# A change to a kernel

A Trainium2 kernel in raw Bass. Each change is traced through the code before it is run; then its result is given, and at the end why.

## The inputs

From the reference program:

~~~python
D_MODEL = 1024
BATCH = 1
SEQ = 256
DEPTH = 1
DEC_BATCH = 8
DEC_SEQ = 4
PAST_LEN = 2048
PAGE_SIZE = 128
D_MIX = D_MODEL
D_CONV = D_MIX // 2
D_POOL = D_MIX - D_CONV
CONV_HEADS = 8
CONV_W = 3
POOL_WINDOWS = (2, 4, 8, 16)
N_POOL_GROUPS = len(POOL_WINDOWS)
POOL_GROUP = D_POOL // N_POOL_GROUPS
POOL_BUF = max(POOL_WINDOWS) - 1
D_IN = 3 * D_CONV + D_POOL
N_EXPERTS = 32
TOP_K = 4
D_FF = D_MODEL
SWIGLU_LIMIT = 7.0
SWIGLU_ALPHA = 1.702
EPS = 1e-5
kernel_name = "hymba_conv_pool_moe_step"
_drawn_inputs = setup_inputs
def setup_inputs(seed: int = 0) -> dict:
    key = jax.random.key(seed)
    ks = jax.random.split(key, 20)
    f = jnp.float32
    n = lambda k, s, sc: jax.random.normal(k, s, f) * sc
    return {
        "x_prompt": n(ks[0], (BATCH, SEQ, D_MODEL), 1.0),
        "x_sample": n(ks[1], (DEC_BATCH, DEC_SEQ, D_MODEL), 1.0),
        "state_conv": n(ks[2], (DEPTH, DEC_BATCH, CONV_W - 1, D_CONV), 1.0),
        "state_pool": n(ks[3], (DEPTH, DEC_BATCH, POOL_BUF, D_POOL), 1.0),
        "norm_mix_g": 1.0 + n(ks[4], (DEPTH, D_MODEL), 0.01),
        "w_in": n(ks[5], (DEPTH, D_MODEL, D_IN), D_MODEL ** -0.5),
        "conv_w": n(ks[6], (DEPTH, CONV_W, D_CONV), CONV_W ** -0.5),
        "pool_w": n(ks[7], (DEPTH, N_POOL_GROUPS, POOL_GROUP, POOL_GROUP), POOL_GROUP ** -0.5),
        "pool_scale": 1.0 + n(ks[8], (DEPTH, D_POOL), 0.1),
        "w_out": n(ks[9], (DEPTH, D_MIX, D_MODEL), D_MIX ** -0.5),
        "norm_ffn_g": 1.0 + n(ks[10], (DEPTH, D_MODEL), 0.01),
        "router_w": n(ks[11], (DEPTH, D_MODEL, N_EXPERTS), D_MODEL ** -0.5),
        "router_b": n(ks[12], (DEPTH, N_EXPERTS), 0.01),
        "exp_w1": n(ks[13], (DEPTH, N_EXPERTS, D_MODEL, 2 * D_FF), D_MODEL ** -0.5),
        "exp_b1": n(ks[14], (DEPTH, N_EXPERTS, 2 * D_FF), 0.01),
        "exp_w2": n(ks[15], (DEPTH, N_EXPERTS, D_FF, D_MODEL), D_FF ** -0.5),
        "exp_b2": n(ks[16], (DEPTH, N_EXPERTS, D_MODEL), 0.01),
        "final_norm_g": 1.0 + n(ks[17], (D_MODEL,), 0.01),
    }
def setup_inputs(seed=0):
    import zlib
    import numpy as np
    out = dict(_drawn_inputs(seed))
    spreads = {}
    factors = {'router_b': 2.938, 'exp_b1': 8.0, 'exp_b2': 8.0, 'final_norm_g': 5.725}
    for name, (base, spread) in spreads.items():
        noise = np.random.default_rng([zlib.crc32(name.encode()), seed]).standard_normal(out[name].shape)
        drawn = base * np.exp(spread * noise) if base else spread * noise
        out[name] = __import__('jax').numpy.asarray(drawn.astype(out[name].dtype))
    for name, factor in factors.items():
        out[name] = (out[name] * factor).astype(out[name].dtype)
    return out
~~~

## The kernel

This version passes the check below. Parts that the changes do not touch are left out, as marked.

~~~python
from contextlib import ExitStack
import concourse.bass as bass
from concourse import mybir
F32 = mybir.dt.float32
F32R = mybir.dt.float32r
BF16 = mybir.dt.bfloat16
I32 = mybir.dt.int32
U32 = mybir.dt.uint32
ALU = mybir.AluOpType
ACT = mybir.ActivationFunctionType
AX = mybir.AxisListType
P = 128
# ... lines 13 to 19 left out
SLOTS = 64
# ... lines 21 to 25 left out
    def inc(self, instruction, by=1):
# ... lines 27 to 30 left out
def hybrid_moe_layer(nc, x_prompt, x_sample, state_conv, state_pool, norm_mix_g, w_in, conv_w,
# ... lines 32 to 37 left out
    T = NP + NS
    DC, DPL = state_conv.shape[3], state_pool.shape[3]
    CB, PB = state_conv.shape[2], state_pool.shape[2]
    E = router_w.shape[2]
# ... lines 42 to 47 left out
    PAIRS = E // 2
    HALF = PAIRS // 2
    ROUNDS = (T + SLOTS - 1) // SLOTS
# ... lines 51 to 58 left out
    with ctx:
# ... lines 60 to 67 left out
        rows_all = sb("rows_all", [P, 15, D])
# ... lines 69 to 91 left out
        before = sb("before", [P, P], F32R)
# ... lines 93 to 301 left out
        cache_ready = sem("cache_ready")
# ... lines 303 to 343 left out
        y_high_ready = sem("y_high_ready")
        y_low_ready = sem("y_low_ready")
# ... lines 346 to 356 left out
        def gather_order(h, b):
            return (0, 1) if isinstance(h, int) and h + b == 1 else (1, 0)
# ... lines 359 to 382 left out
        def reg(engine, value, top):
            return value if isinstance(value, int) else engine.snap(value, min_val=0, max_val=top)
        def more_rounds(engine):
            return engine.value_load(more_i[0:1, 0:1], min_val=0, max_val=ROUNDS - 1)
        def rounds_after_first(engine, more, run):
            with engine.If(more > 0):
                with engine.Fori(1, ROUNDS) as r:
# ... lines 390 to 395 left out
        def _(sp):
# ... lines 397 to 448 left out
            def load_held():
                rows = exp_w1[0][PAIRS * 2 - 4, 0:4 * P, :]
                nc.sync.dma_start(held[:], rows.rearrange("(p j) n -> p j n", j=4)[:, 0:2]).then_inc(held_landed, 16)
            def load_late():
                rows = exp_w1[0][PAIRS * 2 - 6, 0:4 * P, :]
                nc.sync.dma_start(late, rows.rearrange("(p j) n -> p j n", j=4)[:, 0:2]).then_inc(late_landed, 16)
            def load_late_half():
                rows = exp_w1[0][PAIRS * 2 - 6, 0:4 * P, :]
# ... lines 457 to 465 left out
            def load_period(h, b, pair, last=False, kept=False, half=False):
                first = 4 if b else -2
                for i in range(4):
                    sp.wait_ge(used, 12 * h + first + i - 3)
                    slot = (first + i) % UNITS
                    if last and i == 3:
                        load_w1(pair, i, slot, 0, 2, w1_half_landed)
                        load_w1(pair, i, slot, 2, 4)
                    elif half and i == 0:
                        load_behind_half(pair, slot)
                    else:
                        load_w1(pair, i, slot, first=2 if kept and i == 0 else 0)
                for i in range(2):
                    sp.wait_ge(used, 12 * h + first + 4 + i - 3)
                    slot = (first + 4 + i) % UNITS
                    if last:
                        load_w2_rows(pair - 1, i, slot, 0, 2, half_landed[slot])
                        load_w2_rows(pair - 1, i, slot, 2, 4, landed[slot])
                    else:
                        for e in range(2):
                            load_w2(pair - 1, i, e, slot)
            def load_second():
                sp.wait_ge(row_used, 1)
                load_w1(1, 0, 0, 0, 1, begun_landed[0])
                for i in range(2):
                    sp.wait_ge(half_used, i + 1)
                    load_w1(1, i, i, 0 if i else 1, 2, begun_landed[i])
                for i in range(2):
                    sp.wait_ge(used, i + 1)
                    load_w1(1, i, i, 2, 4)
                for i in range(2, 4):
                    sp.wait_ge(half_used, i + 1)
                    load_w1(1, i, i, 0, 2, begun_landed[i])
                    sp.wait_ge(used, i + 1)
                    load_w1(1, i, i, 2, 4)
                for i in range(2):
                    sp.wait_ge(half_used, 5 + i)
                    load_w2(0, i, 0, i)
                    sp.wait_ge(used, 5 + i)
                    load_w2(0, i, 1, i)
            def load_last(h):
                for i in range(2):
                    slot = (i - 2) % UNITS
                    sp.wait_ge(used, 12 * h - 2 + i - 3)
                    if i == 0:
                        load_w2_rows(PAIRS - 1, i, slot, 0, 2, half_landed[slot])
                        load_w2_rows(PAIRS - 1, i, slot, 2, 4, landed[slot])
                    else:
                        load_w2_rows(PAIRS - 1, i, slot, 0, 2, half_landed[slot])
                        load_w2_columns(PAIRS - 1, i, slot, 0, 2, 4, third_landed)
                        load_w2_columns(PAIRS - 1, i, slot, 1, 2, 4, landed[slot])
            def pairs(r):
                h0 = reg(nc.sync, r * HALF, ROUNDS * HALF)
                if not isinstance(r, int):
                    load_last(h0)
                    load_first(h0, 0)
                    load_late()
                    load_late_half()
                    load_held()
                if isinstance(r, int):
# ... lines 526 to 537 stand in the diff
                load_period(h7, 1, PAIRS - 1, last=True)
            def load_step(i, a):
                load_w1(0, i, i, 2 * a, 2 * a + 2, landed[i] if a else begun_landed[i])
            for i in range(2):
                for j in range(2):
                    sp.wait_ge(w_mix_used, KD * (2 * i + j + 1))
                    load_step(i, j)
            load_held()
            sp.wait_ge(z_conv_made, 1)
            load_late()
            sp.wait_ge(w_mix_used, IN_BLOCKS + KD)
            load_step(2, 1)
            sp.wait_ge(last_ready, 2)
            load_step(3, 0)
            sp.wait_ge(w_mix_used, IN_BLOCKS + KD + KC)
            load_w1(0, 2, 2, 0, 1, begun_landed[2])
            sp.wait_ge(w_mix_used, IN_BLOCKS + 2 * KD)
            load_w1(0, 2, 2, 1, 2, begun_landed[2])
            last_rows = exp_w1[0][1, 4 * P:8 * P, :].rearrange("(p j) n -> p (j n)", j=4)
            nc.sync.dma_start(ring_flat[:, 3, 7 * D:8 * D], last_rows[:, 7 * D:8 * D]).then_inc(quarter_landed, 16)
            sp.wait_ge(logit_parts_ready, 1)
            load_late_half()
            sp.wait_ge(x1_turned, 2 * NTILE + 1)
            nc.sync.dma_start(ring_flat[:, 3, 4 * D:7 * D], last_rows[:, 4 * D:7 * D]).then_inc(landed[3], 16)
            pairs(0)
            sp.wait_ge(counts_ready, 1)
            more = more_rounds(nc.sync)
            rounds_after_first(nc.sync, more, pairs)
            h8 = reg(nc.sync, more * HALF + HALF, ROUNDS * HALF)
            load_last(h8)
            sp.wait_ge(third_landed, 4 * h8)
            nc.sync.dma_start(gain_final, final_norm_g[None, :].to_broadcast([P, D])).then_inc(g_final_landed, 16)
            for t in range(2):
                sp.wait_ge(final_act, t + 1)
                sp.wait_ge(final_dve, t + 1)
                nc.sync.dma_start(y_prompt[0][t * P:(t + 1) * P, :], x_norm[:, t, :]).then_inc(stored, 16)
            sp.wait_ge(stored, 16 * 4)
            sp.wait_ge(cache_stored, 16 * 4)
        @block.tensor
        def _(pe):
# ... lines 578 to 599 left out
            for j in range(4):
# ... lines 601 to 603 left out
                elif j == 1:
# ... lines 605 to 608 left out
                for k in range(KD):
                    if j == 0 and k == 0:
                        pe.wait_ge(x_low_ready, 1)
                    elif j == 0:
# ... lines 613 to 752 left out
            def gather(h, b):
                pe.wait_ge(place_ready, 2 * h + b + 1)
                if isinstance(h, int) and h + b == 1:
# ... lines 756 to 772 left out
                       start=False, stop=True).then_inc(first_ready, 1)
            def gather_right():
                pe.wait_ge(first_read, 1)
                pe.wait_ge(place_right_ready, 1)
                pe.wait_ge(thirds_ready, NTILE)
                pe.wait_ge(middle_moved, 1)
                for k in range(4):
                    last = gather_block(1, k)
                last.then_inc(first_ready, KD - len(FIRST_BANKS))
            def turn_back(h, b):
                pe.wait_ge(gated_ready, 2 * h + b + 1)
                for t in range(NTILE):
                    last = nc.tensor.transpose(psum[:, 6, t * P:t * P + rows[t]], gated[0:rows[t], t],
                                               ident[0:rows[t], 0:rows[t]])
                last.then_inc(back_ready, 1)
            def turn_hidden(h, b, bank=6):
                for c in range(2):
                    pe.wait_ge(h_ready, 4 * h + 2 * b + c - 1)
                    for k in range(4):
                        last = nc.tensor.transpose(psum[:, bank + c, k * P:(k + 1) * P],
                                                   gate_act[:, c, k * P:(k + 1) * P], ident[:])
                    last.then_inc(h_t_ready, 1)
            def turn_caches():
                def turn(rows_out, columns):
                    return mm(rows_out, columns, ident[:], start=True, stop=True, skip_group_check=True)
                pe.wait_ge(last_ready, 2)
                for i in range(KC):
                    own = slice(i * P, (i + 1) * P)
                    turn(psum[0:CB, CACHE_BANK, own], u_first[:, i, :])
                    turn(psum[32:32 + NB * CB, CACHE_BANK, own], u_last[:, i, :])
                    turn(psum[64:64 + PB, CACHE_BANK, own], v_first[:, i, :])
                    last = turn(psum[96:96 + NS, CACHE_BANK, own], v_last[:, i, :])
                last.then_inc(cache_ready, 1)
            def first_product(h, b, i, j, first=False, split=False, kept=None, halves=False, half=None):
                kk, e = divmod(i, 2)
                at_unit = i if first else (4 if b else -2) + i
                slot = at_unit % UNITS
                direct = first and isinstance(h, int)
                own, own_landed, loads = kept or (None, None, 0)
                if j == 0:
                    if direct or (isinstance(h, int) and h + b == 1):
                        pe.wait_ge(begun_landed[slot], 16 * ((1, 3), (1, 2), (2, 3), (1, 2))[i][b])
                    if kept:
                        pe.wait_ge(own_landed, 2 * h + loads)
                if j == 2 and half is not None:
                    pe.wait_ge(late_half_landed, 2 * h + loads)
                if j == 0:
                    if halves:
                        pe.wait_ge(w1_half_landed, 2 * h + 2)
                if direct and (i, j) == (3, 3):
                    pe.wait_ge(quarter_landed, 16)
                if j == (2 if direct or kept or halves else 0):
                    pe.wait_ge(landed[slot], arrivals(h, at_unit))
                for g in range(2):
                    bank = 2 * g + e
                    if split and b == 0 and i == 1 and j == 0 and g == 1:
                        add_b1(h, b, (3,))
                    if split and b == 1 and i == 0 and j < 2 and g == 1 - j:
                        pe.wait_ge(h_ready, 1 + j)
                        add_b1(h, b, (2 + j,))
                    for c in range(2):
                        columns = slice((2 * g + c) * BANK, (2 * g + c + 1) * BANK)
                        if half is not None and j == 2 and g == 0:
                            weights = half[:, columns]
                        elif kept and j < 2:
                            weights = own[:, j, columns]
                        else:
                            weights = ring_w1[:, slot, j, columns]
                        last = mm(psum[c * SLOTS:(c + 1) * SLOTS, bank, :], gathered_t[:, 4 * kk + j, e, :], weights,
                                  start=False, stop=(kk == 1 and j == 3), skip_group_check=True)
                if j == 3:
                    last.then_inc(used, 1)
                elif direct and i + j == 0:
                    last.then_inc(row_used, 1)
                elif j == 1 and isinstance(h, int) and (direct or (h + b == 1 and i < 2)):
                    last.then_inc(half_used, 1)
            def second_product(h, b, at_unit, i):
                slot = at_unit % UNITS
                pe.wait_ge(h_t_read, 4 * h + 2 * b)
                pe.wait_ge(landed[slot], arrivals(h, at_unit))
                for j in range(4):
                    for c in range(YN):
                        for e in range(2):
                            last = mm(psum[e * SLOTS:(e + 1) * SLOTS, 4 + c, :], h_t[:, 4 * i + j, e, :],
                                      ring_w2[:, slot, e, j, c * BANK:(c + 1) * BANK],
                                      start=False, stop=(i == 1 and j == 3), skip_group_check=True)
                        if i == 1 and j == 3 and c < YN - 1:
                            last.then_inc(y_ready, 1)
                    if j == 3:
                        last.then_inc(used, 1)
            def half_product(h8, hidden, slot, i, a, y_bank):
                if a == 0:
                    pe.wait_ge(half_landed[slot], 4 * h8)
                else:
                    pe.wait_ge(landed[slot], 64 * h8)
                for j in (2 * a, 2 * a + 1):
                    for c in range(YN):
                        for e in range(2):
                            last = mm(psum[e * SLOTS:(e + 1) * SLOTS, y_bank + c, :], hidden[:, 4 * i + j, e, :],
                                      ring_w2[:, slot, e, j, c * BANK:(c + 1) * BANK],
                                      start=False, stop=(i == 1 and j == 3), skip_group_check=True)
                        if i == 1 and j == 3 and c < YN - 1:
                            last.then_inc(y_ready, 1)
                if a == 1:
                    last.then_inc(used, 1)
            def last_unit(h8):
                for c, j in [(c, j) for a in range(2) for c in range(YN) for j in (2 * a, 2 * a + 1)]:
                    if (c, j) == (0, 0):
                        pe.wait_ge(half_landed[3], 4 * h8)
                    if (c, j) == (0, 2):
                        pe.wait_ge(third_landed, 4 * h8)
                    if (c, j) == (1, 2):
                        pe.wait_ge(landed[3], 64 * h8)
                    for e in range(2):
                        last = mm(psum[e * SLOTS:(e + 1) * SLOTS, c, :], h_t_last[:, 4 + j, e, :],
                                  ring_w2[:, 3, e, j, c * BANK:(c + 1) * BANK],
                                  start=False, stop=(j == 3), skip_group_check=True)
                    if j == 3:
                        last.then_inc(y_ready if c == 0 else used, 1)
            def return_part(b, j, bank, y, start, stop):
                if j == SAMPLES:
                    for q in range(4):
                        last = mm(psum[q * NS:(q + 1) * NS, bank, 0:QUARTER], back[:, b, NP:T].bitcast(F32),
                                  y[:, q // 2, (q % 2) * QUARTER:(q % 2 + 1) * QUARTER].bitcast(F32),
                                  start=start, stop=stop, skip_group_check=True)
                    return last
                c, t = TILES[j]
                return mm(psum[:, bank, :], back[:, b, t * P:(t + 1) * P], y[:, c, :], start=start, stop=stop,
                          skip_group_check=True)
            def return_rows(b, j, bank, start, stop):
                return_part(b, j, bank, y_high, start, False)
                return return_part(b, j, bank, y_low, False, stop)
            def spread_tile(h, b, j):
                if j < 2:
                    pe.wait_ge(h_t_read, 4 * h + 2 * b - 1 + j)
                    if j == 0:
                        pe.wait_ge(y_low_ready, 4 * h + 2 * b - 2)
                        pe.wait_ge(back_read, 2 * h + b - 1)
                else:
                    pe.wait_ge(spread_read, 10 * h + 5 * b - 11 + j)
                return_rows(b, j, 6 + j % 2, True, True).then_inc(spread, 1)
            def period(h, b, first=False, spreads=True, final=False, kept=None, half=None):
                direct = first and isinstance(h, int)
                second = isinstance(h, int) and h + b == 1
                if not (direct or second):
                    pe.wait_ge(h_ready, 4 * h + 2 * b)
                    add_b1(h, b)
                    pe.wait_ge(gt_read, 16 * h + 8 * b)
                if not (first or second):
                    turn_hidden(h, b)
                steps = [(i, j) for i in range(4) for j in range(4)]
                if direct:
                    steps[0:8] = [(i, j) for a in range(2) for i in range(2) for j in (2 * a, 2 * a + 1)]
                for i, j in steps:
                    if direct and (i, j) == (0, 2):
                        pe.wait_ge(x_norm_ready, 3 * NTILE)
                        pe.wait_ge(x_rest_copied, 2)
                        gather_first((2, 3))
                    if (i, j) == (2, 0):
                        if direct:
                            gather_right()
                        if spreads:
                            pe.wait_ge(spread_read, 10 * h + 5 * b - 5)
                        elif not first:
                            pe.wait_ge(h_t_read, 4 * h + 2 * b)
                        turn_back(h, b)
                    if final and (i, j) == (3, 0):
                        pe.wait_ge(back_read, 2 * h + 2)
                        seed(2)
                    if direct and i % 2 == 0:
                        pe.wait_ge(first_read, 2 * i + j + 1)
                    if second and i % 2 == 0:
                        pe.wait_ge(gt_read, 2 * i + j + 1)
                    first_product(h, b, i, j, first, split=direct or second, kept=kept if i == 0 else None,
                                  halves=final and i == 3, half=half if i == 0 else None)
                    if spreads and (i, j) in ((0, 1), (0, 3), (1, 1)):
                        spread_tile(h, b, 4 * i + j - 1)
                        if 4 * i + j < SPREADS:
                            spread_tile(h, b, 4 * i + j)
                    if second and (i, j) == (0, 3):
                        turn_caches()
                        pe.wait_ge(gt_read, KD)
                        turn_hidden(h, b)
                if not final:
                    gather(h + b, 1 - b)
                if direct:
                    pe.wait_ge(gate_ready, 2)
                    add_b1(h, 1, range(2))
                if not (first or final):
                    pe.wait_ge(y_low_ready, 4 * h + 2 * b - 2)
                    if second:
# ... lines 964 to 999 left out
                    for j in (*LAST_ORDER[3:], SAMPLES):
                        return_part(1, j, LAST_BANKS[j], y_high, start=False, stop=False)
                    pe.wait_ge(y_low_ready, 4 * h8)
                    for j in LAST_ORDER[2:]:
                        return_part(1, j, LAST_BANKS[j], y_low, start=False, stop=True).then_inc(spread, 1)
                    pe.wait_ge(samples_squared, 1)
                    for q in range(4):
                        last = mm(psum[q * NS:(q + 1) * NS, MEAN_BANK, 0:1], pick_table[:, 0:E], sumsq[:, 2, 2:3],
                                  start=True, stop=True, skip_group_check=True)
                    last.then_inc(samples_meaned, 1)
                    for q in range(4):
                        last = mm(psum[0:NS, q // 2, (q % 2) * QUARTER:(q % 2 + 1) * QUARTER], ident[:, q * NS:(q + 1) * NS],
                                  samples_acc, start=True, stop=True, skip_group_check=True)
                    last.then_inc(samples_turned, 1)
                else:
                    pe.wait_ge(spread_read, 10 * h8 - 5)
                    for j in range(SPREADS):
                        if j in (0, 2):
                            pe.wait_ge(y_low_ready, 4 * h8 - 1 + j // 2)
                        if j >= 2:
                            pe.wait_ge(spread_read, 10 * h8 - 6 + j)
                        return_rows(1, j, 6 + j % 2, start=True, stop=True).then_inc(spread, 1)
            def round_of(r):
                h0 = reg(nc.tensor, r * HALF, ROUNDS * HALF)
                if isinstance(r, int):
                    pe.wait_ge(bias_step, 6)
                    pe.wait_ge(x_half_copied, NTILE)
                    keep_awake(1, ident[:], bank=0)
                    add_b1(0, 0, range(3))
                    pe.wait_ge(x_norm_ready, NTILE + 1)
                    pe.wait_ge(first_place_ready, 1)
                    gather_first((0,))
                    pe.wait_ge(most_read, 1)
                    gather_first((1,))
                else:
                    finish(reg(nc.tensor, r * HALF - 1, ROUNDS * HALF), h0)
                    pe.wait_ge(spread_read, 10 * h0)
# ... lines 1037 to 1048 stand in the diff
                    pe.wait_ge(counts_ready, 1)
                    more = more_rounds(nc.tensor)
                h7 = reg(nc.tensor, r * HALF + HALF - 1, ROUNDS * HALF)
                period(h7, 0, kept=(held, held_landed, 2))
                period(h7, 1, final=True)
                return more
            more = round_of(0)
            with nc.tensor.If(more < 1):
                finish(HALF - 1, HALF, end=True)
            with nc.tensor.Else():
                with nc.tensor.Fori(1, ROUNDS) as r:
                    with nc.tensor.If(more >= r):
                        round_of(r)
                    nc.tensor.nop()
                finish(reg(nc.tensor, more * HALF + HALF - 1, ROUNDS * HALF),
                       reg(nc.tensor, more * HALF + HALF, ROUNDS * HALF), end=True)
            nc.tensor.nop()
        @block.scalar
        def _(act):
            A = nc.scalar.activation
            nc.scalar.dma_start(x_first[:, 1, :], x_prompt[0][P:2 * P, :]).then_inc(x_landed[1], 16)
            nc.scalar.dma_start(vec_rows[G_MIX:G_MIX + KD, :],
                                norm_mix_g[0].rearrange("(k c) -> k c", c=P)).then_inc(vec_begun, 16)
            nc.scalar.dma_start(x_first[0:NS, 2, :], x_sample.rearrange("b t d -> (b t) d")).then_inc(x_landed[2], 16)
            act.wait_ge(presets_made, 1)
            A(warm[:], half[:, 0:1], ACT.Square)
            def high_parts(first, end):
                for c in range(first, end):
                    if c >= IN_BLOCKS:
                        k, n = OUT_BLOCKS[c - IN_BLOCKS]
                        block = w_out_sb[:, k, n * BANK:(n + 1) * BANK]
                    else:
                        block = w_in_sb[:, c // KD, c % KD, :]
                    if c == 0:
                        act.wait_ge(w_in_begun, 16)
                    elif c == 1:
                        act.wait_ge(w_in_next, 16)
                    elif c == 2:
                        act.wait_ge(w_in_second, 16)
                    elif c == 4:
                        act.wait_ge(w_in_third, 16)
                    elif c == IN_BLOCKS:
                        act.wait_ge(w_out_landed, 16)
                    elif c < IN_BLOCKS and (c % KD == 0 or c == 6):
# ... lines 1093 to 1204 left out
            lower(0)
            upper(2)
            def copy_gathered(h, b):
                for i, c in enumerate(gather_order(h, b)):
                    act.wait_ge(g_ready, 4 * h + 2 * b + i - 1)
                    for k in range(4):
                        gain_gathered(4 * c + k, psum[:, 6 + c, k * P:(k + 1) * P]).then_inc(gt_read, 1)
            def copy_hidden_t(h, b, hidden=h_t, bank=6):
                for c in range(2):
                    act.wait_ge(h_t_ready, 4 * h + 2 * b + c - 1)
                    A(hidden[:, :, c, :].rearrange("p (a j) n -> p a j n", a=2),
                      psum[:, bank + c, :].rearrange("p (j a n) -> p a j n", j=4, a=2), ACT.Copy).then_inc(h_t_read, 1)
            def copy_caches():
                act.wait_ge(cache_ready, 1)
                for at_row, n in ((0, CB), (32, NB * CB), (64, PB), (96, NS)):
                    last = A(cache_rows[at_row:at_row + n], psum[at_row:at_row + n, CACHE_BANK, :], ACT.Copy)
                last.then_inc(cache_read, 1)
            def store_caches():
                act.wait_ge(cache_read, 1)
                nc.scalar.dma_start(new_conv_prompt[0, 0], cache_rows[0:CB]).then_inc(cache_stored, 16)
                nc.scalar.dma_start(new_conv_sample[0].rearrange("b j c -> (b j) c"),
                                    cache_rows[32:32 + NB * CB]).then_inc(cache_stored, 16)
                nc.scalar.dma_start(new_pool_prompt[0, 0], cache_rows[64:64 + PB]).then_inc(cache_stored, 16)
                nc.scalar.dma_start(new_pool_sample[0][:, PB - NT:PB, :], cache_rows[96:96 + NS]).then_inc(cache_stored, 16)
            def sigmoids(h, b):
                for c in range(2):
                    act.wait_ge(gate_ready, 4 * h + 2 * b + c + 1)
                    A(sig[:, c, :], gate_act[:, c, :], ACT.Sigmoid, scale=SWIGLU_ALPHA).then_inc(sig_ready, 1)
            def write_seed(j):
                c, t = TILES[j]
                A(psum[:, LAST_BANKS[j], :], x_acc[:, t, c * BANK:(c + 1) * BANK], ACT.Copy).then_inc(seeds_written, HALF)
            def high_y(h, b, at_used, y_bank=4):
                for c in range(YN):
                    if c < YN - 1:
                        act.wait_ge(y_ready, 2 * h + b)
                    else:
                        act.wait_ge(used, at_used)
                    A(y_high[:, c, :], psum[:, y_bank + c, :], ACT.Copy, scale=gate_of[:, 1 - b:2 - b]).then_inc(y_high_ready, 1)
            def period(h, b, first=False, final=False):
                second = isinstance(h, int) and h + b == 1
                if second:
                    copy_caches()
                if not first:
                    copy_hidden_t(h, b)
                if second:
                    store_caches()
                if final:
                    act.wait_ge(spread_read, 10 * h + 5 * b - 5)
                    write_seed(3)
                sigmoids(h, b)
                if final:
                    copy_hidden_t(h, b + 1, h_t_last, bank=0)
                    act.wait_ge(h_ready, 4 * h + 2 * b + 2)
                    write_seed(0)
                    write_seed(1)
                if not final:
                    copy_gathered(h + b, 1 - b)
                if not first:
                    act.wait_ge(back_read, 2 * h + b)
                    if isinstance(h, int) and h + b == 1:
                        act.wait_ge(cache_stored, 16 * 4)
                    high_y(h, b, 12 * h + (10 if b else 4))
            def finish(h8):
                act.wait_ge(back_read, 2 * h8)
                high_y(h8, 0, 12 * h8, y_bank=0)
            def round_of(r):
                h0 = reg(nc.scalar, r * HALF, ROUNDS * HALF)
                if isinstance(r, int):
                    copy_first(2)
                    copy_first(3)
                    for i in range(1, len(THIRDS)):
                        lower(i)
                        if i + 2 < len(THIRDS):
                            upper(i + 2)
                    for k in range(4, KD):
                        copy_first(k)
                else:
                    finish(h0)
# ... lines 1283 to 1294 stand in the diff
                period(h7, 1, final=True)
            round_of(0)
            act.wait_ge(counts_ready, 1)
            more = more_rounds(nc.scalar)
            rounds_after_first(nc.scalar, more, round_of)
            h8 = reg(nc.scalar, more * HALF + HALF, ROUNDS * HALF)
            finish(h8)
            for n, j in enumerate(LAST_ORDER):
                if j == SAMPLES:
                    continue
                c, t = TILES[j]
                act.wait_ge(spread, 10 * h8 - 9 + n)
                A(work[:, t, c * BANK:(c + 1) * BANK], psum[:, LAST_BANKS[j], :], ACT.Square, scale=D ** -0.5,
                  accum_out=sumsq_right[:, t:t + 1] if c else sumsq[:, 2, t:t + 1]).then_inc(squares, 1)
            act.wait_ge(rms_ready, 4)
            for i, j in enumerate(FINAL_ACT):
                c, t = TILES[j]
                act.wait_ge(gained, i + 1)
                own = x_norm[:, t, c * BANK:(c + 1) * BANK]
                A(own, own, ACT.Copy, scale=rms[:, 2, t:t + 1]).then_inc(final_act, 1)
            act.wait_ge(final_dve, 4)
            nc.scalar.dma_start(y_sample.rearrange("b t n -> (b t) n"), samples_out).then_inc(stored, 16)
        @block.vector
        def _(dve):
            V = nc.vector
            step = Counter(dve_step)
            def then(ins):
                step.inc(ins)
                dve.wait_ge(dve_step, step.now())
            V.memset(sumsq[:], 1.0)
            V.memset(sumsq_right[:], 0.0)
            V.memset(rms[:], 1.0)
            V.memset(half[:], -0.5)
            V.memset(logits[:, :, 0:E], -3.0e38)
            for i in range(TOP_K):
                V.memset(logits[:, :, E + i:E + i + 1], FILLERS[i])
                V.memset(top8[:, :, 2 * i + 1:2 * i + 2], FILLERS[i])
# ... lines 1332 to 1477 left out
            def is_first(h, b):
                return isinstance(h, int) and h + b == 0
# ... lines 1480 to 1562 left out
            def period(h, b, pair, first=False, spreads=True, final=False):
                at_first = 12 * h + (5 if b else 1 if first else -1)
                if spreads:
                    for j in range(SPREADS):
                        add_spread(h, b, j)
                if not final:
                    dve.wait_ge(used, at_first)
                    pick_w1(pair + 1)
                    if first and isinstance(h, int):
                        dve.wait_ge(first_ready, KD)
                    else:
                        dve.wait_ge(g_ready, 4 * h + 2 * b)
                    build_place(h + b, 1 - b, pair + 1)
                copy_back(h, b)
                if not final:
                    build_gated(h + b, 1 - b, pair + 1)
                if not first:
                    V.tensor_copy(pick_b2[:], picked(pair - 1)).then_inc(picked_b2, 1)
                activate(h, b, 12 * h + (8 if b else 4 if first else 2))
                if final:
                    dve.wait_ge(used, 12 * h + 9)
                    V.tensor_copy(pick_b2[:], picked(PAIRS - 1)).then_inc(picked_b2, 1)
                if not first:
                    low_y(h, b)
# ... lines 1587 to 1612 left out
            def round_of(r):
                h0 = reg(nc.vector, r * HALF, ROUNDS * HALF)
                if not isinstance(r, int):
# ... lines 1616 to 1618 left out
                    dve.wait_ge(slot_step, r)
                    build_place(h0, 0, 0)
                build_gated(h0, 0, 0)
                if isinstance(r, int):
                    dve.wait_ge(most_read, 1)
                    then(V.tensor_scalar(more_f[:], most[:], float(SLOTS), None, ALU.is_gt))
                    for r_more in range(2, ROUNDS):
                        then(V.scalar_tensor_tensor(out=more_f[:], in0=most[:], scalar=float(r_more * SLOTS),
                                                    in1=more_f[:], op0=ALU.is_gt, op1=ALU.add))
                    V.tensor_copy(more_i[:], more_f[:]).then_inc(counts_ready, 1)
                    for part in (1, 2):
                        last = V.tensor_copy(rank[part * NS:(part + 1) * NS, 2, 0:E], rank[0:NS, 2, 0:E])
                    then(last)
                    V.tensor_tensor(place[:], slots_of(), own(rank, 0), ALU.is_equal).then_inc(place_right_ready, 1)
                    for t in range(2):
                        dve.wait_ge(x_norm_ready, 2 * NTILE + 2 + t)
                        V.tensor_copy(x_acc[:, t, BANK:2 * BANK], psum[:, TURNED_BANKS[1][t], :]).then_inc(x_rest_copied, 1)
                    def take_upper(i):
                        t, c = THIRDS[i]
                        dve.wait_ge(upper_ready, i + 1)
                        if i >= 2:
                            dve.wait_ge(thirds_ready, i - 1)
                        V.tensor_tensor(rest[i % 2][0:rows[t]], normed(t)[:, c * BANK:(c + 1) * BANK], third(i, 0),
                                        ALU.subtract).then_inc(rest_ready, 1)
                    def take_middle(i):
                        t, c = THIRDS[i]
                        dve.wait_ge(middle_ready, i + 1)
                        V.tensor_tensor(third(i, 2), rest[i % 2][0:rows[t]], middle[0:NS] if t == 2 else third(i, 1),
                                        ALU.subtract).then_inc(thirds_ready, 1)
                    dve.wait_ge(x_rest_copied, 2)
                    take_upper(0)
                    for i in range(len(THIRDS)):
                        if i + 1 < len(THIRDS):
                            take_upper(i + 1)
                        dve.wait_ge(rest_ready, i + 1)
                        take_middle(i)
# ... lines 1655 to 1666 stand in the diff
                period(h7, 1, PAIRS - 1, final=True)
            round_of(0)
            dve.wait_ge(counts_ready, 1)
            more = more_rounds(nc.vector)
            rounds_after_first(nc.vector, more, round_of)
            finish_last(reg(nc.vector, more * HALF + HALF, ROUNDS * HALF))
            dve.wait_ge(squares, LAST_SQUARES)
            V.scalar_tensor_tensor(out=rms[:, 2, 0:2], in0=sumsq[:, 2, 0:2], scalar=EPS, in1=sumsq_right[:, 0:2],
                                   op0=ALU.add, op1=ALU.add).then_inc(rms_ready, 1)
            dve.wait_ge(rms_ready, 4)
            for j in FINAL_DVE:
                own = last_place(j)
                V.scalar_tensor_tensor(out=x_norm[own], in0=psum[:, LAST_BANKS[j], :], scalar=rms[:, 2, own[1]:own[1] + 1],
                                       in1=gain_final[own[0], own[2]], op0=ALU.mult, op1=ALU.mult).then_inc(final_dve, 1)
            dve.wait_ge(samples_turned, 1)
            for c in range(YN):
                own = slice(c * BANK, (c + 1) * BANK)
                V.scalar_tensor_tensor(out=samples_out[:, own], in0=psum[0:NS, c, :], scalar=rms[0:NS, 2, 2:3],
                                       in1=gain_final[0:NS, own], op0=ALU.mult, op1=ALU.mult).then_inc(final_dve, 1)
        @block.gpsimd
        def _(pool):
            G = nc.gpsimd
            G.memset(ident[:], 0.0)
            G.memset(ones[:].bitcast(F32), 1.0).then_inc(pool_step, 1)
            pool.wait_ge(pool_step, 1)
            G.affine_select(out=ident[:], in_=ident[:], compare_op=ALU.not_equal, fill=1.0, base=0,
                            pattern=[[-1, P]], channel_multiplier=1).then_inc(consts_made, 1)
            G.affine_select(out=before_made[:], in_=ones[:].bitcast(F32), compare_op=ALU.is_ge, fill=0.0, base=-1,
                            pattern=[[1, P]], channel_multiplier=-1).then_inc(pool_step, 1)
            pool.wait_ge(pool_step, 2)
            G.tensor_copy(before[:], before_made[:])
            G.iota(slot_id[:], pattern=[[1, SLOTS]], base=1, channel_multiplier=0, allow_small_or_imprecise_dtypes=True)
            G.iota(ramp[:], pattern=[[1, 16]], base=1, channel_multiplier=0,
                   allow_small_or_imprecise_dtypes=True).then_inc(consts_made, 1)
            pool.wait_ge(presets_made, 1)
            step = Counter(pool_step)
# ... lines 1703 to 1745 left out
~~~

## The check

Each version is built for the chip and then run in the instruction-level simulator with its race detector on. The run must end, and the outputs must be finite and agree with the reference within bounds. A version can fail by a data race, a semaphore race, a deadlock, NaN or inf, wrong values, a read of memory that it has not written, or a refusal by the build. The simulator fills memory that was never written with NaN and refuses most reads of bytes that still belong to an earlier tile.

## Change 1, to the kernel above

~~~diff
--- before.py
+++ after.py
@@ -526,12 +526,11 @@
                     load_second()
                 else:
                     load_period(h0, 1, 1)
+                load_period(reg(nc.sync, r * HALF + 1, ROUNDS * HALF), 0, 2)
                 with nc.sync.Fori(1, HALF - 2) as m:
-                    h = reg(nc.sync, r * HALF + m, ROUNDS * HALF)
-                    load_period(h, 0, m * 2)
-                    load_period(h, 1, m * 2 + 1)
+                    load_period(reg(nc.sync, r * HALF + m, ROUNDS * HALF), 1, m * 2 + 1)
+                    load_period(reg(nc.sync, r * HALF + m + 1, ROUNDS * HALF), 0, m * 2 + 2)
                 h6 = reg(nc.sync, r * HALF + HALF - 2, ROUNDS * HALF)
-                load_period(h6, 0, PAIRS - 4)
                 load_period(h6, 1, PAIRS - 3, half=True)
                 h7 = reg(nc.sync, r * HALF + HALF - 1, ROUNDS * HALF)
                 load_period(h7, 0, PAIRS - 2, kept=True)
@@ -1037,12 +1036,11 @@
                     gather(h0, 0)
                 period(h0, 0, first=True, spreads=False)
                 period(h0, 1, spreads=False)
+                period(reg(nc.tensor, r * HALF + 1, ROUNDS * HALF), 0)
                 with nc.tensor.Fori(1, HALF - 2) as m:
-                    h = reg(nc.tensor, r * HALF + m, ROUNDS * HALF)
-                    period(h, 0)
-                    period(h, 1)
+                    period(reg(nc.tensor, r * HALF + m, ROUNDS * HALF), 1)
+                    period(reg(nc.tensor, r * HALF + m + 1, ROUNDS * HALF), 0)
                 h6 = reg(nc.tensor, r * HALF + HALF - 2, ROUNDS * HALF)
-                period(h6, 0)
                 period(h6, 1, kept=(late, late_landed, 4), half=late_half)
                 more = None
                 if isinstance(r, int):
@@ -1283,12 +1281,11 @@
                     copy_gathered(h0, 0)
                 period(h0, 0, first=True)
                 period(h0, 1)
+                period(reg(nc.scalar, r * HALF + 1, ROUNDS * HALF), 0)
                 with nc.scalar.Fori(1, HALF - 2) as m:
-                    h = reg(nc.scalar, r * HALF + m, ROUNDS * HALF)
-                    period(h, 0)
-                    period(h, 1)
+                    period(reg(nc.scalar, r * HALF + m, ROUNDS * HALF), 1)
+                    period(reg(nc.scalar, r * HALF + m + 1, ROUNDS * HALF), 0)
                 h6 = reg(nc.scalar, r * HALF + HALF - 2, ROUNDS * HALF)
-                period(h6, 0)
                 period(h6, 1)
                 h7 = reg(nc.scalar, r * HALF + HALF - 1, ROUNDS * HALF)
                 period(h7, 0)
@@ -1655,12 +1652,11 @@
                     dve.wait_ge(thirds_ready, len(THIRDS))
                 period(h0, 0, 0, first=True, spreads=False)
                 period(h0, 1, 1, spreads=False)
+                period(reg(nc.vector, r * HALF + 1, ROUNDS * HALF), 0, 2)
                 with nc.vector.Fori(1, HALF - 2) as m:
-                    h = reg(nc.vector, r * HALF + m, ROUNDS * HALF)
-                    period(h, 0, m * 2)
-                    period(h, 1, m * 2 + 1)
+                    period(reg(nc.vector, r * HALF + m, ROUNDS * HALF), 1, m * 2 + 1)
+                    period(reg(nc.vector, r * HALF + m + 1, ROUNDS * HALF), 0, m * 2 + 2)
                 h6 = reg(nc.vector, r * HALF + HALF - 2, ROUNDS * HALF)
-                period(h6, 0, PAIRS - 4)
                 period(h6, 1, PAIRS - 3)
                 h7 = reg(nc.vector, r * HALF + HALF - 1, ROUNDS * HALF)
                 period(h7, 0, PAIRS - 2)
~~~

### Trace

1. The hunks, in order.
   - Sync: `load_period(·,0,2)` for `r * HALF + 1` moves ahead of the loop. The body becomes (m,1), (m+1,0), and `load_period(h6, 0, PAIRS - 4)` goes. It touches ring slots, `used` and `landed`.
   - Tensor: the same rotation of `period`. It touches PSUM banks 0 to 7, `gathered_t`, `h_t`, and `h_ready`, `gt_read`, `h_t_read`, `h_t_ready`, `used`, `half_used`, `cache_ready`.
   - Scalar: the same rotation. It touches `h_t`, `gathered_t`, `cache_rows`, `cache_stored`.
   - Vector: the same rotation with pair arguments 2, `m * 2 + 1` and `m * 2 + 2`.

2. Sequence of (h, b). With E = 32, PAIRS = 16 and HALF = 8, `Fori(1, HALF - 2)` runs m = 1 to 5.
   - Before: (1,0),(1,1),…,(5,0),(5,1), then (6,0),(6,1).
   - After: (1,0), then m=1 gives (1,1),(2,0); m=3 gives (3,1),(4,0); m=5 gives (5,1),(6,0); then (6,1).
   - The order is identical on all four engines.

3. Pair numbers. (1,0) gets 2. At m=1, (1,1) gets 3 and (2,0) gets 4. At m=5, (5,1) gets 11 and (6,0) gets 12 = PAIRS - 4. These match the earlier values, so the arithmetic of the rotation holds.

4. Types. Does the peeled call behave like the loop call? `reg` has `return value if isinstance(value, int) else engine.snap(...)`. In round 0, `round_of(0)` and `pairs(0)` pass r as the int 0, so `r * HALF + 1` is the Python int 1. Inside the loop, h was a snapped register value. Every test `isinstance(h, int) and h + b == 1` was true only for period (0,1). It is now also true for (1,0), since 1 + 0 == 1. In later rounds r is a register value, so only round 0 is affected.

5. Sync hunk. The printed `load_period` has no such test. For (1,0) its waits are `used` ≥ 12 - 2 + i - 3 = 7, 8, 9, 10, then 11, 12, as before. `arrivals` is left out. No fault is printed here.

6. Tensor, start of period(1, 0). `direct` is False because `first` is False, and `second` is True. Three things are therefore skipped:
   - `if not (direct or second)`: `pe.wait_ge(h_ready, 4 * h + 2 * b)` = 4, `add_b1(h, b)`, and `pe.wait_ge(gt_read, 16 * h + 8 * b)` = 16;
   - `if not (first or second): turn_hidden(h, b)`.
   
   What remains at step (0,0) is `pe.wait_ge(gt_read, 2 * i + j + 1)`, which is `gt_read` ≥ 1.

7. Who writes `gathered_t` for (1,0)? Period (0,1) ends on PE with `gather(1, 0)`. ACT then runs `copy_gathered(1, 0)`, whose eight writes raise `gt_read` from 8 to 16. The wait for 1 was met by the copies for (0,1), which PE had already awaited with `pe.wait_ge(gt_read, KD)`. `first_product(1,0,0,0)` reads `gathered_t[:, 0, e, :]` with nothing printed ordering it after those ACT writes.

8. Does another wait order it? `first_product` at j == 0 waits `begun_landed[slot]` for 16 and `landed[slot]`. Both are counted by weight DMAs, which sync issues after `used`, a PE semaphore. `used` carries nothing from ACT's later copies. `second_product(0,1,…)`, as printed, would wait `h_t_read` ≥ 2, which is the copy of the previous hidden block and precedes `copy_gathered(1, 0)` on ACT. The tail of `period` after `if second:` is left out, but in the earlier text the ordering for (1,0) was supplied by the skipped lines. The suspicion stands: a read of SBUF unordered with its writer.

9. The same instruction on PSUM. `first_product` writes banks `2 * g + e`, that is 0 to 3. DVE's `activate(0,1)` is what `h_ready` 4 reports. DVE's `build_place(1,0)` comes before that activation, so PE's `place_ready` ≥ 3 does not cover it. Without the `h_ready` wait, PE writes to the banks holding (0,1) are unordered with their readers. The Trainium skill's PSUM page says engines must be guarded by bank and quadrant, as concurrent access collides. The slow weight load may keep the accesses apart in time, but that is timing, not order.

10. Bias. With `split=direct or second`, only `add_b1(h, b, (3,))` runs for (1,0) at (1,0). Banks 0, 1 and 2 are never started for this period: `range(2)` was seeded by the direct period for (0,1), with 2 and 3 by the b == 1 split. The matmuls have `start=False`, so they add onto old sums. Values would be wrong if the run got that far.

11. Can it get that far? Here `spreads` is True, unlike the true second period, which passes `spreads=False`. After step (0,1), `spread_tile(1, 0, 0)` waits `h_t_read` ≥ 4 - 1 + 0 = 3.
    - ACT's `copy_hidden_t(0,1)` brought `h_t_read` to 2.
    - The third comes from `copy_hidden_t(1,0)`, which waits `h_t_ready` ≥ 4 + 0 + 0 - 1 = 3.
    - That increment comes from `turn_hidden(1,0)`, which PE now issues only under `if second and (i, j) == (0, 3)`, later in its own stream.
    
    PE waits for ACT and ACT for PE. This is a certain hang on every schedule, two steps after the access of step 7.

12. Scalar hunk. ACT's period(1,0) also runs `copy_caches()`. `cache_ready` ≥ 1 is already true, so it rereads CACHE_BANK and rewrites `cache_rows`. The old stores were awaited by `cache_stored` ≥ 64, so that rewrite is ordered against them. `store_caches` would follow `copy_hidden_t`, so it is never reached.

13. Vector hunk. The printed `period` tests only `first and isinstance(h, int)`, and `first` is False here. `build_place(1, 1, 3)` and the `used` ≥ 11 wait are unchanged.

14. Weighing. The int 1 turns (1,0) into a second "second" period. The first faulty instruction is the matmul at (0,0), which reads `gathered_t` and writes banks 0 and 2 without the `gt_read` 16 and `h_ready` 4 waits. The hang at the `h_t_read` ≥ 3 wait follows after step (0,1), and wrong sums would come later still. A detector that goes by ordering should report the unordered access before PE stops. If it needed overlap in time, the hang would be reported instead. The forecast is a data race, with deadlock the close second.

Verdict before the run: it fails with a data race (chance of passing: 2 in 100).

### Result

The version failed with a data race.

~~~text
RaceCondition: Single-core race (core 0)
WRITE(rows_all) without proper synchronization with prior op READ(y_high_65) which is DVE instruction #198, but this WRITE is only synchronized with DVE instructions through #194.
Prior Instruction I-6709 : DVE TensorScalarPtr wait:S[y_high_ready]>=1 out=[dt.float32r@y_low_66_set:[[1024, 128], [1, 512]]] in=[dt.float32@psum_set+2048:[[4096, 128], [1, 512]], dt.float32@gate_of_set:[[2, 128], [1, 1]], dt.float32@y_high_65_set:[[1024, 128], [1, 512]]] op0=AluOpType.mult reverse0=False op1=AluOpType.subtract reverse1=False apply_transpose=False is_tensor_scalar_addr=False is_scalar_tensor_tensor=True is_tensor_tensor_scan=False negate_second_output=False  update:S[y_low_ready]++1
Current Instruction I-5811 : ACT Activation wait:S[cache_ready]>=1 out=[dt.float32@rows_all_set+13312:[[15360, 2], [1, 512]]] in=[dt.float32@psum_set+2560:[[4096, 2], [1, 512]], 0, 1, 0] func=ActivationFunctionType.Copy 
~~~

## Trying a fix

Steps 4 and 12 found the repeated `copy_caches`, but step 12 missed its reader. ACT's I-5811 is the `CB`-row copy (`cache_ready`>=1, psum+2560), writing `rows_all` at column 13312. DVE's I-6709, #198, still reads `y_high` there after `y_high_ready`>=1, that is in `low_y(0, 1)`; ACT is synchronized only through #194. In `period(0, 1)` the cache copy precedes `high_y`; repeated at (1, 0), it follows it. The peeled scalar line set this off: `r * HALF + 1` is int 1 in round 0, so `second` holds. Tensor has the same slip. A repair must give (1, 0) a register h again. Rewriting the printed tests would miss any left-out one, and `gather(1, 0)` already took the int branch before the change. A one-trip `Fori` supplies it; vector gets it too, as its helpers are left out.

~~~diff
--- before.py
+++ after.py
@@ -1037,5 +1037,6 @@
                 period(h0, 0, first=True, spreads=False)
                 period(h0, 1, spreads=False)
-                period(reg(nc.tensor, r * HALF + 1, ROUNDS * HALF), 0)
+                with nc.tensor.Fori(1, 2) as m:
+                    period(reg(nc.tensor, r * HALF + m, ROUNDS * HALF), 0)
                 with nc.tensor.Fori(1, HALF - 2) as m:
                     period(reg(nc.tensor, r * HALF + m, ROUNDS * HALF), 1)
@@ -1282,5 +1283,6 @@
                 period(h0, 0, first=True)
                 period(h0, 1)
-                period(reg(nc.scalar, r * HALF + 1, ROUNDS * HALF), 0)
+                with nc.scalar.Fori(1, 2) as m:
+                    period(reg(nc.scalar, r * HALF + m, ROUNDS * HALF), 0)
                 with nc.scalar.Fori(1, HALF - 2) as m:
                     period(reg(nc.scalar, r * HALF + m, ROUNDS * HALF), 1)
@@ -1653,5 +1655,6 @@
                 period(h0, 0, 0, first=True, spreads=False)
                 period(h0, 1, 1, spreads=False)
-                period(reg(nc.vector, r * HALF + 1, ROUNDS * HALF), 0, 2)
+                with nc.vector.Fori(1, 2) as m:
+                    period(reg(nc.vector, r * HALF + m, ROUNDS * HALF), 0, 2)
                 with nc.vector.Fori(1, HALF - 2) as m:
                     period(reg(nc.vector, r * HALF + m, ROUNDS * HALF), 1, m * 2 + 1)
~~~

With h from a loop register, `second` is False at (1, 0): the caches are copied once, and PE regains the `h_ready` and `gt_read` waits, `add_b1` and `turn_hidden`. Order and counts equal those of the passing kernel, and the rotated body stays. The new risks are a build that folds or refuses a one-trip loop, one more loop register, and a left-out helper that treats the literal pair 2 differently. All look small; sync's printed code has no int test. Chance of passing: 88 in 100.

The patched version failed with a data race.

~~~text
RaceCondition: Single-core race (core 0)
WRITE(rows_all) without proper synchronization with prior op READ(y_high_65) which is DVE instruction #198, but this WRITE is only synchronized with DVE instructions through #194.
Prior Instruction I-6737 : DVE TensorScalarPtr wait:S[y_high_ready]>=1 out=[dt.float32r@y_low_66_set:[[1024, 128], [1, 512]]] in=[dt.float32@psum_set+2048:[[4096, 128], [1, 512]], dt.float32@gate_of_set:[[2, 128], [1, 1]], dt.float32@y_high_65_set:[[1024, 128], [1, 512]]] op0=AluOpType.mult reverse0=False op1=AluOpType.subtract reverse1=False apply_transpose=False is_tensor_scalar_addr=False is_scalar_tensor_tensor=True is_tensor_tensor_scan=False negate_second_output=False  update:S[y_low_ready]++1
[cut]
~~~

### A second try, on top of the first

The run shows that the first patch fell short: DVE #198 (now I-6737) still reads `y_high` against a write of `rows_all`, synchronized only through #194. The current instruction is cut; it is likely again ACT's second cache copy. The printed route to that copy is `second`, so a one-trip `Fori` likely yields m as an int, `reg` passes it on, and 1 + 0 == 1 still holds. In `period(0, 1)`, `copy_caches` precedes the `high_y` whose data #198 reads; the repetition follows it. The repair can say (0, 1) in the tests themselves: both `second` lines, both tests in `first_product`, and the `cache_stored` wait. `gather` and `gather_order` stay, because `gather(1, 0)` and `copy_gathered(1, 0)` matched them with an int before the change. The futile loops go.

~~~diff
--- before.py
+++ after.py
@@ -810,5 +810,5 @@
                 own, own_landed, loads = kept or (None, None, 0)
                 if j == 0:
-                    if direct or (isinstance(h, int) and h + b == 1):
+                    if direct or (isinstance(h, int) and (h, b) == (0, 1)):
                         pe.wait_ge(begun_landed[slot], 16 * ((1, 3), (1, 2), (2, 3), (1, 2))[i][b])
                     if kept:
@@ -844,5 +844,5 @@
                 elif direct and i + j == 0:
                     last.then_inc(row_used, 1)
-                elif j == 1 and isinstance(h, int) and (direct or (h + b == 1 and i < 2)):
+                elif j == 1 and isinstance(h, int) and (direct or ((h, b) == (0, 1) and i < 2)):
                     last.then_inc(half_used, 1)
             def second_product(h, b, at_unit, i):
@@ -913,5 +913,5 @@
             def period(h, b, first=False, spreads=True, final=False, kept=None, half=None):
                 direct = first and isinstance(h, int)
-                second = isinstance(h, int) and h + b == 1
+                second = isinstance(h, int) and (h, b) == (0, 1)
                 if not (direct or second):
                     pe.wait_ge(h_ready, 4 * h + 2 * b)
@@ -1037,6 +1037,5 @@
                 period(h0, 0, first=True, spreads=False)
                 period(h0, 1, spreads=False)
-                with nc.tensor.Fori(1, 2) as m:
-                    period(reg(nc.tensor, r * HALF + m, ROUNDS * HALF), 0)
+                period(reg(nc.tensor, r * HALF + 1, ROUNDS * HALF), 0)
                 with nc.tensor.Fori(1, HALF - 2) as m:
                     period(reg(nc.tensor, r * HALF + m, ROUNDS * HALF), 1)
@@ -1241,5 +1240,5 @@
                     A(y_high[:, c, :], psum[:, y_bank + c, :], ACT.Copy, scale=gate_of[:, 1 - b:2 - b]).then_inc(y_high_ready, 1)
             def period(h, b, first=False, final=False):
-                second = isinstance(h, int) and h + b == 1
+                second = isinstance(h, int) and (h, b) == (0, 1)
                 if second:
                     copy_caches()
@@ -1261,5 +1260,5 @@
                 if not first:
                     act.wait_ge(back_read, 2 * h + b)
-                    if isinstance(h, int) and h + b == 1:
+                    if isinstance(h, int) and (h, b) == (0, 1):
                         act.wait_ge(cache_stored, 16 * 4)
                     high_y(h, b, 12 * h + (10 if b else 4))
@@ -1283,6 +1282,5 @@
                 period(h0, 0, first=True)
                 period(h0, 1)
-                with nc.scalar.Fori(1, 2) as m:
-                    period(reg(nc.scalar, r * HALF + m, ROUNDS * HALF), 0)
+                period(reg(nc.scalar, r * HALF + 1, ROUNDS * HALF), 0)
                 with nc.scalar.Fori(1, HALF - 2) as m:
                     period(reg(nc.scalar, r * HALF + m, ROUNDS * HALF), 1)
@@ -1655,6 +1653,5 @@
                 period(h0, 0, 0, first=True, spreads=False)
                 period(h0, 1, 1, spreads=False)
-                with nc.vector.Fori(1, 2) as m:
-                    period(reg(nc.vector, r * HALF + m, ROUNDS * HALF), 0, 2)
+                period(reg(nc.vector, r * HALF + 1, ROUNDS * HALF), 0, 2)
                 with nc.vector.Fori(1, HALF - 2) as m:
                     period(reg(nc.vector, r * HALF + m, ROUNDS * HALF), 1, m * 2 + 1)
~~~

Every printed test that made (1, 0) a second "second" period now accepts only (0, 1). ACT then copies the caches once, before `high_y`, and PE regains `h_ready` 4, `gt_read` 16, the bias starts and `turn_hidden`. The gather order still matches between PE and ACT. The risk is a similar sum test in a left-out helper, such as `arrivals`, `add_b1`, `activate` or `low_y`, which would now meet int 1 with b 0; a hidden deadlock or wrong values could then show. Chance of passing: 77 in 100.

The patched version passed the check.

The pass confirms that limiting the five tests to (0, 1) cures the fault; the rotation and int 1 stay, and nothing is given up. No hunk was run alone, nor the version on a chip.

The first try's "A repair must give (1, 0) a register h again" is false: int 1 passed. The same race came back, which speaks against its "`second` is False", though the cut message does not name the writing instruction. "no int test" is false too: `pairs` tests r. The vector loop guessed at left-out helpers; `Fori` yielding an int stays inferred.

## Why change 1 failed

The rule, from the message, is that a write must be ordered after an earlier read of the same bytes. A wait for a count that the same engine already awaited in an earlier period, such as `cache_ready` ≥ 1 at (1, 0), orders nothing new.

In the passing kernel the copy ran once, before `high_y`, and `act.wait_ge(cache_stored, 16 * 4)` let its stores finish first.

On a chip (not run) y_high could be overwritten under its reader, and the printed semaphores leave PE and ACT waiting on each other, so harm is real.

The trace in hindsight. Step 4 decided it: the int makes (1, 0) a second "second" period. The pair reported was missed: step 12 checked the repeated copy only against the old stores, not against the DVE read of y_high.

False:
- Step 4, "true only for period (0,1)": the test in `gather` also held for `gather(0, 1)`, called in period (0, 0), and for `gather(1, 0)`, called in period (0, 1).
- Step 6, "Three things": it lists four statements.
- Step 7, "ends on PE with `gather(1, 0)`": in period (0, 1) the `y_low_ready` wait and the tail under `if not (first or final)` follow that gather.
- Step 8, "which sync issues after `used`": the first `begun_landed` loads, which meet the wait for 16, follow `w_mix_used`, and later ones also `row_used` or `half_used`.
- Step 14, "first faulty instruction is the matmul": the first report names ACT's copy. Its "wrong sums would come later still" is false too: by step 10 the matmuls at (0, 0) already add onto old sums in banks 0 and 2, before the hang.

Steps 8 and 10 rest partly on the left-out tail of PE's `period`. No run reported the races of steps 7 and 9 or the hang of step 11; the patched version restores the early `turn_hidden`, so it lacks that hang.

To carry over. When a loop trip is peeled so that an index turns from a register value into a Python int, re-evaluate every `isinstance(h, int)` test for it. For each instruction that then runs a second time, check whether its waits are already met and, where they are, whether anything else orders it after the other users of the bytes it touches. For each wait that is now skipped, check what else gives its order.
